# A change to a kernel

A Trainium2 kernel in raw Bass. Each change is traced through the code before it is run; then its result is given, and at the end why.

## The inputs

From the reference program:

~~~python
D_MODEL = 1024
BATCH = 1
SEQ = 512
DEPTH = 2
DEC_BATCH = 8
DEC_SEQ = 8
PAST_LEN = 2048
PAGE_SIZE = 128
N_A_LAYERS = DEPTH // 2
N_B_LAYERS = DEPTH - N_A_LAYERS
A_EXPAND = 128
A_HEADS = D_MODEL // A_EXPAND
A_DK = A_EXPAND
A_DV = D_MODEL // A_HEADS
A_CHUNK = 64
B_HEADS = 16
B_HEAD_DIM = D_MODEL // B_HEADS
Q_BLOCK = 128
D_FF = ((8 * D_MODEL // 3 + 255) // 256) * 256
RMS_EPS = 1e-6
MASK_VALUE = -1e30
MIN_F = 1e-30
kernel_name = 'hgrn2_fox_yoco_step'
F32 = jnp.float32
_drawn_inputs = setup_inputs
def setup_inputs(seed: int = 0) -> dict:
    key = jax.random.key(seed)
    ks = jax.random.split(key, 24)
    n_pages = PAST_LEN // PAGE_SIZE
    n_used = DEC_BATCH * n_pages
    n_pool = (5 * n_used + 3) // 4
    res = (2 * DEPTH) ** -0.5
    sd = D_MODEL ** -0.5
    def nrm(k, shape, s):
        return s * jax.random.normal(k, shape, F32)
    def gain(k, shape):
        return 1.0 + 0.05 * jax.random.normal(k, shape, F32)
    page_table = jax.random.permutation(ks[6], n_pool)[:n_used].reshape(DEC_BATCH, n_pages).astype(jnp.int32)
    return {
        'x_prompt': nrm(ks[0], (BATCH, SEQ, D_MODEL), 1.0),
        'x_sample': nrm(ks[1], (DEC_BATCH, DEC_SEQ, D_MODEL), 1.0),
        'state_hgrn': nrm(ks[2], (N_A_LAYERS, DEC_BATCH, A_HEADS, A_DK, A_DV), 0.5),
        'cache_k': nrm(ks[3], (n_pool, PAGE_SIZE, B_HEADS, B_HEAD_DIM), 1.0),
        'cache_v': nrm(ks[4], (n_pool, PAGE_SIZE, B_HEADS, B_HEAD_DIM), 1.0),
        'cache_logf': jax.nn.log_sigmoid(3.0 + jax.random.normal(ks[5], (n_pool, PAGE_SIZE, B_HEADS), F32)),
        'page_table': page_table,
        'a_norm': gain(ks[7], (N_A_LAYERS, D_MODEL)),
        'a_w_in': nrm(ks[8], (N_A_LAYERS, D_MODEL, 2 * A_HEADS * A_DK + 2 * A_HEADS * A_DV), sd),
        'a_lb': nrm(ks[9], (N_A_LAYERS, A_HEADS * A_DK), 0.5),
        'a_onorm': gain(ks[10], (N_A_LAYERS, A_DV)),
        'a_w_out': nrm(ks[11], (N_A_LAYERS, A_HEADS * A_DV, D_MODEL), sd * res),
        'kv_norm': gain(ks[12], (D_MODEL,)),
        'w_kvf': nrm(ks[13], (D_MODEL, 2 * B_HEADS * B_HEAD_DIM + B_HEADS), sd),
        'b_f': 3.0 + nrm(ks[14], (B_HEADS,), 0.1),
        'k_norm': gain(ks[15], (B_HEAD_DIM,)),
        'b_norm': gain(ks[16], (N_B_LAYERS, D_MODEL)),
        'b_wq': nrm(ks[17], (N_B_LAYERS, D_MODEL, B_HEADS * B_HEAD_DIM), sd),
        'q_norm': gain(ks[18], (N_B_LAYERS, B_HEAD_DIM)),
        'b_wo': nrm(ks[19], (N_B_LAYERS, B_HEADS * B_HEAD_DIM, D_MODEL), sd * res),
        'ffn_norm': gain(ks[20], (DEPTH, D_MODEL)),
        'w_gate_up': nrm(ks[21], (DEPTH, D_MODEL, 2 * D_FF), sd),
        'w_down': nrm(ks[22], (DEPTH, D_FF, D_MODEL), (D_FF ** -0.5) * res),
    }
def setup_inputs(seed=0):
    import zlib
    import numpy as np
    out = dict(_drawn_inputs(seed))
    spreads = {}
    factors = {'cache_logf': 2.934, 'a_onorm': 3.198, 'b_norm': 8.0, 'q_norm': 8.0}
    for name, (base, spread) in spreads.items():
        noise = np.random.default_rng([zlib.crc32(name.encode()), seed]).standard_normal(out[name].shape)
        drawn = base * np.exp(spread * noise) if base else spread * noise
        out[name] = __import__('jax').numpy.asarray(drawn.astype(out[name].dtype))
    for name, factor in factors.items():
        out[name] = (out[name] * factor).astype(out[name].dtype)
    return out
~~~

## The kernel

This version passes the check below. Parts that the changes do not touch are left out, as marked.

~~~python
from contextlib import ExitStack
import numpy as np
import concourse.bass as bass
from concourse import mybir
F32 = mybir.dt.float32
F32R = mybir.dt.float32r
I32 = mybir.dt.int32
ACT = mybir.ActivationFunctionType
ALU = mybir.AluOpType
AX = mybir.AxisListType
P = 128
D = 1024
KD = D // P
SEQ = 512
NB, NQ = 8, 8
# ... lines 16 to 19 left out
BH, DH = 16, 64
FF = 2816
KF = FF // P
PAGES, PAGE = 16, 128
PAST = PAGES * PAGE
# ... lines 25 to 35 left out
def shape_constants():
# ... lines 37 to 39 left out
    c = {
# ... lines 41 to 43 left out
        "c_headmean": (i[:, None] // DH == i[None, :] // DH) / DH,
# ... lines 45 to 52 left out
        "c_rowhead": np.tile(np.repeat(i[:, None] // NQ % 2 == np.arange(2)[None, :], DH, axis=1), (1, 2)),
# ... lines 54 to 62 left out
class Core:
# ... lines 64 to 67 left out
    def page(self, sp, b, p):
        at = b * PAGES + p
# ... lines 70 to 217 left out
def hgrn_layer(k, gain, next_weights):
    nc, ps = k.nc, k.ps
# ... lines 220 to 230 left out
    with ExitStack() as st:
# ... lines 232 to 261 left out
        with nc.Block() as block:
# ... lines 263 to 304 left out
            def _(pe):
# ... lines 306 to 321 left out
                def tile(out, a, b):
                    return pe.matmul(out, a, b, start=True, stop=True, skip_group_check=True)
                def scores(h):
                    kk, qq = keys[:, h % 2], q[:, h % 2]
                    pe.wait_ge(e["decayed"], h + 1)
                    pe.wait_ge(e["evicted"], UNITS * h + V + 1)
                    if h > 0:
                        if turns[h] == 6:
                            pe.wait_ge(e["logged"], h)
                        else:
                            pe.wait_ge(first.raw, 4)
                        pe.wait_ge(e["keyrows"], h)
                        pe.wait_ge(e["squared"], h)
                    for c in range(4):
                        pe.transpose(ps[:, turns[h], c * P:(c + 1) * P], v[:, c * P:(c + 1) * P], k.ident[:])
                        pe.transpose(ps[:, turns[h] + 1, c * P:(c + 1) * P], kd[:, c * P:(c + 1) * P], k.ident[:])
                    pe.transpose(ps[0:NS, 4, 384:512], v[:, SEQ:T], k.ident[:])
                    pe.transpose(ps[0:NS, 3, 384:512], kd[:, SEQ:T], k.ident[:]).then_inc(e["turned"], 1)
                    pe.wait_ge(e["even"], h + 1)
                    if h > 0:
                        pe.wait_ge(e["attended"], h)
                        pe.wait_ge(e["placed"], h)
                    for a in range(4):
                        for l in range(DIAG + 1):
                            for c in range(4):
                                cols = slice(a * P + 32 * c, a * P + 32 * (c + 1))
                                left, right = (kk, qq) if l == DIAG else (x[l], x[l])
                                at = a % 2 * 192 + l * 32
                                tile(ps[rows(c), 2 + a // 2, at:at + 32], left[:, cols], right[:, cols])
                        for c in (0, 2):
                            s = a * P + 32 * c
                            tile(ps[rows(c), 4, a * 96:a * 96 + 32], x[5][:, s:s + 32], x[5][:, s + 32:s + 64])
                        for c in (0, 1):
                            s = a * P + 32 * c
                            tile(ps[rows(c), 4, a * 96 + 32:a * 96 + 96], x[6][:, s:s + 32], x[6][:, a * P + 64:(a + 1) * P])
                    for l in range(SLEVELS + 1):
                        for c in range(2):
                            cols = slice(SEQ + 32 * c, SEQ + 32 * (c + 1))
                            left, right = (kk, qq) if l == SLEVELS else (x[l], x[l])
                            mm = tile(ps[rows(c), 2, 384 + l * 32:384 + (l + 1) * 32], left[:, cols], right[:, cols])
                    mm.then_inc(e["scored"], 1)
# ... lines 363 to 372 left out
                def outputs(h):
# ... lines 374 to 382 left out
                    for b in range(NB):
                        for r in (slice(0, 64), slice(64, P)):
                            mm = pe.matmul(ps[r, 5, b * NQ:(b + 1) * NQ], s0[:, b, r], qd[:, h % 2, SEQ + b * NQ:SEQ + (b + 1) * NQ],
                                           start=False, stop=True, skip_group_check=True)
# ... lines 387 to 404 left out
                for p in range(H):
# ... lines 406 to 409 left out
                    if p >= 1:
                        scores(p - 1)
# ... lines 412 to 420 left out
                scores(H - 1)
# ... lines 422 to 561 left out
            def _(dve):
                STEPS = LEVELS + 1
                def lower_bound():
                    dve.wait_ge(first.late, 16 * len(k.late_loads))
                    dve.tensor_scalar(k.qn8[:], k.qn[:], DH ** -0.5, None, ALU.mult)
# ... lines 567 to 702 left out
class PastDecay:
    TURN, SUM, SPILL, FETCH, STORE, NEW, STORE_NEW, SHIFT = 7, 9, 3, 5, 14, 11, 14, 17
    PAGES_AT = 20
    def __init__(self, k, pages, shift):
        self.k, self.pages, self.shift = k, pages, shift
        self.shifted, self.spilled = (k.sem("pd_" + n) for n in ("shifted", "spilled"))
        self.pages_loaded, self.gather, self.newloaded = (k.sem("pd_" + n) for n in ("pages", "gathered", "newloaded"))
# ... lines 710 to 712 left out
    def load_pages(self, sp):
        k = self.k
        sp.dma_start(self.pages[:], k.w["page_table"].rearrange("b p -> (b p)").unsqueeze(1)).then_inc(self.pages_loaded, 16)
    def fetch(self, pool):
        pool.wait_ge(self.pages_loaded, 16)
        pool.indirect_dma_start(self.gathered, None, self.k.w["cache_logf"].rearrange("n t h -> n (t h)"),
                                bass.IndirectOffsetOnAxis(ap=self.pages[:, 0:1], axis=0)).then_inc(self.gather, 16)
    def room(self, st, x_at):
# ... lines 721 to 725 left out
        self.off, self.lnew = k.sb(st, "pd_off", [P, PAGES + 1]), k.sb(st, "pd_lnew", [P, NQ])
# ... lines 727 to 747 left out
    def load_shift(self, sp):
        sp.wait_ge(self.newstored, 32)
        for c in range(4):
            for a in range(2):
                at = a * DH + c * 2 * NQ
# ... lines 753 to 822 left out
    def pool_new(self, pool):
# ... lines 824 to 834 left out
        pool.wait_ge(self.offset, PAGES + 1)
        pool.tensor_scalar(self.cnew[:, 0, :], tile[:, at], self.off[:, PAGES:PAGES + 1], None, ALU.subtract).then_inc(self.cum, 1)
# ... lines 837 to 843 left out
class Pages:
# ... lines 845 to 847 left out
    def __init__(self, k):
# ... lines 849 to 853 left out
        while len(self.order) < 2 * NB * PAGES:
            if n < NB * PAGES:
                self.order += [("k", n), ("k", n + 1)] if n % 2 == 0 else []
            self.order += [("v", m) for m in self.mixed_at(n)]
            n += 1
        self.index = {page: l for l, page in enumerate(self.order)}
    def mixed_at(self, n):
        last, lag = NB * PAGES, self.LAG
        if n < last:
            return [n - lag] if n >= lag else []
        return [m for m in (last - lag + 2 * (n - last), last - lag + 2 * (n - last) + 1) if m < last]
    def add(self, homes):
        self.homes += homes
    def home(self, which, m):
        return self.homes[self.index[which, m] % self.HOMES]
    def done(self, which, m):
        l = self.index[which, m]
        return self.loaded[l % self.HOMES], (l // self.HOMES + 1) * 16
    def load(self, sp, l, number=None):
        which, m = self.order[l]
        if number is None:
            number = self.number(sp, l)
        sp.dma_start(self.homes[l % self.HOMES], self.caches[which][bass.ds(number, 1)].rearrange("o t n -> t (o n)")
                     ).then_inc(self.loaded[l % self.HOMES], 16)
    def number(self, sp, l):
        _, m = self.order[l]
        return self.k.page(sp, m // PAGES, m % PAGES)
def attention(k, kf, qf, vrows, oT, past, pages, row_stored, room):
    nc, ps = k.nc, k.ps
    e = {n: k.sem("at_" + n) for n in (
        "const", "fixed", "selected", "filled", "scored", "saved", "mx", "max", "exp", "sum", "inv", "queries", "tailed",
        "vnew", "mixed", "om", "rload", "newrows", "selloaded", "headed")}
    u = {n: k.sem("pa_" + n) for n in (
        "const", "rounded", "ones", "qhigh", "khigh", "qlow", "klow", "rows", "scored", "max", "exp", "inv", "scaled", "mixed", "done")}
    copied = {n: k.sem("at_copied_" + n) for n in ("act", "dve")}
    nextw = {n: k.sem("at_next_" + n) for n in ("loaded", "high", "low")}
    G, C, J = 4, 4, KD
    KSTEPS, LAST = NB * PAGES, NB * PAGES + 11
    RING, KSLOTS = 3, 4
    MIX_BANK, UNIT_BANK, OUT_BANK = 5, 6, 7
    TILE, VW = 2 * 2 * NQ, 2 * P
    U, PR, PT = 8, 3, 2
    FIRST_UNIT, PAIR_STEPS = 20, 15
    TURN_LAG, MIX_LAG, OUT_LAG = 2, 4, 11
    def exp_step(c, half):
        return PAGES * (c + 1) + (2 + half if c < NB - 1 else 1)
    def prob_step(c, half):
        return PAGES * (c + 1) + (5 if c < NB - 1 else 2) + half
    mixed_last = {m // PAGES: n for n in range(LAST) for m in pages.mixed_at(n) if m % PAGES == PAGES - 1}
    def out_step(c):
        return mixed_last[c] + 1
    def unit_at(n, lag):
        j, i = divmod(n - lag - FIRST_UNIT, PAIR_STEPS)
        return U * j + i if 0 <= j < KD and i < U else None
    def mix_at(n):
        w = unit_at(n, MIX_LAG)
        return w // 2 if w is not None and w % 2 == 0 else None
    ring, ordinal = {}, {"act": {}, "dve": {}}
    def enter(entry, engine):
        ring[entry] = len(ring)
        ordinal[engine][ring[entry]] = len(ordinal[engine])
    for n in range(LAST + 2):
        if n < KSTEPS:
            enter(("key", n, 0), "act")
            enter(("key", n, 1), "dve")
# ... lines 919 to 926 stand in the diff
                    enter(("prob", c, 2 * half), "act")
                    enter(("prob", c, 2 * half + 1), "dve")
            if n == prob_step(c, 1):
                enter(("new", c), "dve")
# ... lines 931 to 936 stand in the diff
    def ring_bank(n):
        return ps[:, 2 + n % RING, :]
    def tile(c):
        return slice(TILE * c, TILE * (c + 1))
    at = [k.pages_at]
    def put(name, shape, dt=F32):
        size = 4
        for d in shape[1:]:
            size *= d
        first, at[0] = at[0], at[0] + (size + 31) // 32 * 32
        return nc.alloc_sbuf_tensor_at("at_" + name, shape, dt, offset=first)
    qa, ka = (put(n, [P, 2, SEQ], F32R) for n in ("qa", "ka"))
    qb, kb = (put(n, [DH + 4, 2, SEQ], F32R) for n in ("qb", "kb"))
    upr, upt = put("upr", [P, PR, SEQ]), put("upt", [P, PT, SEQ])
    assert at[0] >= k.pages_at + 4 * (2 * KF * P + D)
    causal_r, ident_r = put("causal_r", [P, P], F32R), put("ident_r", [P, P], F32R)
    unm, utot, uinv = (put(n, [P, U]) for n in ("unm", "utot", "uinv"))
    causal = upr[:, 0, 0:P]
    kt, pr, pp = put("kt", [P, KSLOTS, SEQ]), put("pr", [P, 2, PAST]), put("pp", [P, PAGES, P])
    qp = put("qp", [P, 2, J, TILE])
    rowr, sel, rowsel = put("rowr", [P, 2, SEQ], F32R), put("sel", [P, G, P]), put("rowsel", [P, G, P], F32R)
    rowl, rown = put("rowl", [2 * BH, P], F32R), put("rown", [2 * BH, NB, NQ], F32R)
    scausal, pickq, rowhead = put("scausal", [P, NQ]), put("pickq", [P, 2 * C * NQ]), put("rowhead", [P, VW])
    mx, tot, nm, total, inv = (put(n, [P, w]) for n, w in (("mx", G + 1), ("tot", 3), ("nm", 1), ("total", 1), ("inv", 2)))
    stail, ptail, om = put("stail", [P, NQ]), put("ptail", [P, NQ]), put("om", [P, VW])
    far = put("pages", [P, 2, D])
    assert at[0] <= nc.sbuf_top, (at[0], nc.sbuf_top)
    vn, ptt, headrow = room[0:NQ, 0:D], room[0:NQ, D:D + P], room[0:2 * BH, D + P:D + 2 * P]
    pages.add([far[:, 0, :], far[:, 1, :], vrows[:, 4, :]])
    assert len(pages.homes) == pages.HOMES
    sample = lambda flat: flat.rearrange("p (j n) -> p j n", j=KD)[:, :, SEQ:T]
    ks, qs = sample(kf), sample(qf)
    def packed(b, r):
        t = qp[DH * r:DH * (r + 1), b % 2]
        return bass.AP(t.tensor, t.offset + r * NQ, [list(t.ap[0]), [C * TILE + 2 * NQ, 2], [TILE, C], [1, NQ]])
    def query(b, r):
        return qs[DH * r:DH * (r + 1), :, b * NQ:(b + 1) * NQ].rearrange("p (a j) n -> p a j n", a=2)
    def pairs(rows, c):
# ... lines 975 to 979 left out
    with nc.Block() as block:
        @block.sync
        def _(sp):
            AHEAD = pages.HOMES // 2 + 2
            def page(l):
                number = pages.number(sp, l)
                if l >= pages.HOMES:
                    which, m = pages.order[l - pages.HOMES]
# ... lines 988 to 991 left out
                elif l == pages.HOMES - 1:
                    sp.wait_ge(row_stored, 128)
                pages.load(sp, l, number)
            def row(b):
                if b >= 2:
                    sp.wait_ge(e["scored"], PAGES * (b - 1))
                sp.dma_start(rowr[:, b % 2, :].bitcast(F32), k.neg_decay[b * BH:(b + 1) * BH].rearrange("h s (g n) -> (h s g) n", g=4)
                             ).then_inc(e["rload"], 16)
            def new_values(c):
                if c >= 1:
                    sp.wait_ge(e["mixed"], c * PAGES)
                sp.dma_start(vn, k.out["v_sample"][c].rearrange("q h d -> q (h d)")).then_inc(e["vnew"], 16)
            def unit_rows(j):
# ... lines 1005 to 1008 left out
                sp.dma_start(qb[DH + 2:DH + 4].bitcast(F32), k.cum_prompt[0:2, 2 * j:2 * j + 2]).then_inc(u["rows"], 16)
                sp.dma_start(kb[DH:DH + 2].bitcast(F32), k.cum_prompt[2:4, 2 * j:2 * j + 2]).then_inc(u["rows"], 16)
# ... lines 1011 to 1013 left out
            for l in range(pages.EARLY, pages.EARLY + 2):
# ... lines 1015 to 1017 left out
            for l in range(pages.EARLY + 2, pages.EARLY + 6):
# ... lines 1019 to 1025 left out
            for l in range(pages.EARLY + 6, pages.HOMES):
# ... lines 1027 to 1030 left out
            l = pages.HOMES
            for n in range(LAST + AHEAD):
                if n % PAGES == AHEAD + 1 and 2 <= n // PAGES + 1 < NB:
                    row(n // PAGES + 1)
# ... lines 1035 to 1039 left out
                while l < len(pages.order) and (l < pages.index["k", n // 2 * 2] if n < KSTEPS else True):
                    page(l)
                    l += 1
                    if n >= KSTEPS and pages.order[l - 1][1] % 2 == 1:
# ... lines 1044 to 1046 left out
        def _(pe):
# ... lines 1048 to 1050 left out
            def key(n, f):
                q, a = divmod(n, 2)
                if a == 0 and f == 0:
                    for p in range(2):
                        pe.wait_ge(*pages.done("k", 2 * q + p))
                x = ring["key", n, f]
                reuse(x)
                for i in range(2):
                    j = C * a + 2 * f + i
                    for p in range(2):
                        mm = pe.transpose(ring_bank(x)[:, (2 * i + p) * P:(2 * i + p + 1) * P],
                                          pages.home("k", 2 * q + p)[:, j * P:(j + 1) * P], k.ident[:])
                mm.then_inc(e["filled"], 1)
            def scores(n):
                b, group, a, half = n // PAGES, n // 4, n % 2, n // 2 % 2
                if n % 4 == 0 and group >= 2:
                    pe.wait_ge(e["saved"], group - 1)
                if n % PAGES == 0:
                    pe.wait_ge(e["queries"], 2 * b + 2)
                wait_copied(pe, ring["key", n, 0])
                wait_copied(pe, ring["key", n, 1])
                for c in range(C):
                    mm = pe.matmul(ps[tile(c), group % 2, half * 2 * P:(half + 1) * 2 * P], qp[:, b % 2, C * a + c, :],
                                   kt[:, (2 * n + c // 2) % KSLOTS, c % 2 * 2 * P:(c % 2 + 1) * 2 * P],
                                   start=n % 4 == 0, stop=False, skip_group_check=True)
                if n % 4 == 3:
                    if n % PAGES == 3:
                        pe.wait_ge(e["rload"], 16 * b + 16)
                        pe.wait_ge(e["selected"], 1)
                    mm = pe.matmul(ps[:, group % 2, :], rowsel[:, group % G, :], rowr[:, b % 2, :], start=False, stop=True,
                                   skip_group_check=True)
                mm.then_inc(e["scored"], 1)
            def tail(b):
                n = ring["tail", b]
                bank = ring_bank(n)
                reuse(n)
                if b == 0:
                    pe.wait_ge(e["const"], 48)
                    pe.wait_ge(e["newrows"], 32)
                    pe.wait_ge(e["fixed"], 2)
                pe.matmul(bank[:, 0:NQ], rowl[:], rown[:, b, :], start=True, stop=False, skip_group_check=True)
                pe.matmul(bank[:, 0:NQ], k.ident[:], scausal[:], start=False, stop=False, skip_group_check=True)
                for a in range(2):
                    for c in range(C):
                        mm = pe.matmul(bank[tile(c), 0:NQ], qp[:, b % 2, C * a + c, :], ks[:, C * a + c, b * NQ:(b + 1) * NQ],
                                       start=False, stop=a == 1, skip_group_check=True)
                mm.then_inc(e["filled"], 1)
# ... lines 1098 to 1108 left out
            def mix(m):
                c, p = divmod(m, PAGES)
                pe.wait_ge(*pages.done("v", m))
                if p == 0 and c > 0:
                    pe.wait_ge(e["om"], c)
                if p % 4 == 0:
                    wait_copied(pe, ring["prob", c, p // 4])
                rows = pages.home("v", m)
                for t in range(C):
                    out = ps[tile(t), MIX_BANK, 0:VW].rearrange("p (a n) -> p a n", a=2)
                    mm = pe.matmul(out, pp[:, p, tile(t)], pairs(rows, t), start=p == 0, stop=False, skip_group_check=True)
                if p == PAGES - 1:
                    wait_copied(pe, ring["new", c])
                    pe.wait_ge(e["vnew"], (c + 1) * 16)
                    for t in range(C):
                        out = ps[tile(t), MIX_BANK, 0:VW].rearrange("p (a n) -> p a n", a=2)
                        mm = pe.matmul(out, ptt[:, tile(t)], pairs(vn, t), start=False, stop=True, skip_group_check=True)
                mm.then_inc(e["mixed"], 1)
            def pick(c):
                n = ring["pick", c]
                pe.wait_ge(e["om"], c + 1)
                reuse(n)
                for a in range(2):
                    mm = pe.matmul(ring_bank(n)[:, a * C * NQ:(a + 1) * C * NQ], om[:, a * P:(a + 1) * P],
                                   pickq[:, a * C * NQ:(a + 1) * C * NQ], start=True, stop=True)
                mm.then_inc(e["filled"], 1)
            def unit_score(w):
                j, a, i = unit(w)
                n = width(w)
                if w == 0:
                    pe.wait_ge(u["rounded"], 2)
                if w % U == 0:
                    pe.wait_ge(u["rows"], 32 * j + 32)
                    pe.wait_ge(u["qhigh"], 4 * j + 4)
                    pe.wait_ge(u["khigh"], 4 * j + 4)
                    pe.wait_ge(u["qlow"], 2 * j + 2)
                    pe.wait_ge(u["klow"], 2 * j + 2)
                if w > 0:
                    pe.wait_ge(u["exp"], w)
                out = ps[:, UNIT_BANK, 0:n]
                pe.matmul(out, qa[:, a, i * P:(i + 1) * P], ka[:, a, 0:n], start=True, stop=False)
                pe.matmul(ps[:, UNIT_BANK, i * P:n], ident_r[:], causal_r[:], start=False, stop=False)
                pe.matmul(out, qb[:, a, i * P:(i + 1) * P], kb[:, a, 0:n], start=False, stop=True).then_inc(u["scored"], 1)
            def unit_turn(w):
                n = ring["unit", w]
                pe.wait_ge(u["scaled"], w + 1)
                reuse(n)
                for c in range(width(w) // P):
                    mm = pe.transpose(ring_bank(n)[:, c * P:(c + 1) * P], upr[:, w % PR, c * P:(c + 1) * P], k.ident[:])
                mm.then_inc(e["filled"], 1)
            def unit_mix(t):
                j, _, i = unit(2 * t)
                if i == 0 and j > 0:
                    pe.wait_ge(u["done"], j)
# ... lines 1163 to 1185 stand in the diff
                            probabilities(c, 2 * half)
# ... lines 1187 to 1199 stand in the diff
                x = ring["key", n, 0]
                act.wait_ge(e["filled"], x + 1)
                if n >= 2:
                    act.wait_ge(e["scored"], n - 1)
                act.activation(kt[:, 2 * n % KSLOTS, :], ring_bank(x), ACT.Copy).then_inc(copied["act"], 1)
            def save(group):
                b, g = divmod(group, G)
                act.wait_ge(e["scored"], 4 * group + 4)
                if b >= 2:
                    act.wait_ge(e["filled"], ring["prob", b - 2, g] + 1)
                act.activation(pr[:, b % 2, g * SEQ:(g + 1) * SEQ], ps[:, group % 2, :], ACT.Identity, bias=past.shift[:, b:b + 1]
                               ).then_inc(e["saved"], 1)
            def exponentials(c, half):
                if half == 0:
                    act.wait_ge(e["max"], c + 1)
                    if c > 0:
                        act.wait_ge(e["sum"], c)
                        act.wait_ge(e["filled"], ring["new", c - 1] + 1)
                    act.activation(ptail[:], stail[:], ACT.Exp, bias=nm[:, 0:1], accum_out=tot[:, 2:3]).then_inc(e["exp"], 1)
                rows = pr[:, c % 2, half * D:(half + 1) * D]
                act.activation(rows, rows, ACT.Exp, bias=nm[:, 0:1], accum_out=tot[:, half:half + 1]).then_inc(e["exp"], 1)
            def probability(c, g):
                n = ring["prob", c, g]
                act.wait_ge(e["filled"], n + 1)
                if c > 0:
                    act.wait_ge(e["mixed"], (c - 1) * PAGES + 4 * g + 4)
                act.activation(pp[:, 4 * g:4 * g + 4, :], ring_bank(n).rearrange("p (a n) -> p a n", a=4), ACT.Copy
                               ).then_inc(copied["act"], 1)
            def query_high(j):
                if j == 0:
                    act.wait_ge(row_stored, 128)
                else:
                    act.wait_ge(u["scored"], U * j)
                for a in range(2):
                    own = slice(DH * a, DH * (a + 1))
                    for out in (qa[own, a, :], qb[0:DH, a, :]):
                        act.activation(out, qf[own, j * T:j * T + SEQ], ACT.Copy).then_inc(u["qhigh"], 1)
            def unit_exponential(w):
                n = width(w)
                act.wait_ge(u["max"], w + 1)
                if w >= PR:
                    act.wait_ge(e["filled"], ring["unit", w - PR] + 1)
                if w >= U:
                    act.wait_ge(u["inv"], w - U + 1)
                act.activation(upr[:, w % PR, 0:n], ps[:, UNIT_BANK, 0:n], ACT.Exp, bias=unm[:, w % U:w % U + 1],
                               accum_out=utot[:, w % U:w % U + 1]).then_inc(u["exp"], 1)
            def unit_copy(w):
                n, x = width(w), ring["unit", w]
                act.wait_ge(e["filled"], x + 1)
                if w >= PT:
                    act.wait_ge(u["mixed"], (w - PT) // 2 + 1)
                act.activation(upt[:, 0, 0:n], ring_bank(x)[:, 0:n], ACT.Copy).then_inc(copied["act"], 1)
            def output(j):
                act.wait_ge(u["mixed"], 4 * j + 4)
                act.activation(oT[:, j * T:j * T + SEQ], ps[:, OUT_BANK, :], ACT.Copy).then_inc(u["done"], 1)
            act.wait_ge(past.shifted, 128)
            for n in range(LAST + 2):
                if n < KSTEPS:
                    key(n)
                if n == 0:
                    act.wait_ge(e["selloaded"], 16)
                    act.activation(rowsel[:], sel[:], ACT.Copy).then_inc(e["selected"], 1)
                if n == 2:
                    act.wait_ge(e["headed"], 16)
                    act.activation(rowl[:], headrow, ACT.Copy).then_inc(e["fixed"], 1)
                if n % 4 == 0 and 4 <= n <= KSTEPS:
                    save(n // 4 - 1)
                for c in range(NB):
                    for half in range(2):
                        if n == exp_step(c, half):
                            exponentials(c, half)
                w = unit_at(n, 1)
                if w is not None:
                    unit_exponential(w)
                w = unit_at(n, TURN_LAG)
                if w is not None and w % 2 == 0:
                    unit_copy(w)
                for c in range(NB):
                    for half in range(2):
                        if n == prob_step(c, half):
                            probability(c, 2 * half)
                j, i = divmod(n - FIRST_UNIT, PAIR_STEPS)
                if i == OUT_LAG and 0 <= j < KD:
                    output(j)
                if n == FIRST_UNIT - 8:
                    query_high(0)
                    act.wait_ge(u["const"], 16)
                    act.activation(causal_r[:], causal, ACT.Copy).then_inc(u["rounded"], 1)
                    act.activation(ident_r[:], k.ident[:], ACT.Copy).then_inc(u["rounded"], 1)
                if i == U + 1 and 0 <= j < KD - 1:
                    query_high(j + 1)
            act.wait_ge(nextw["loaded"], 16)
            act.wait_ge(u["scored"], U * KD)
            act.activation(k.ring[1][:, 0:KD, :], k.ring[0][:, 0:KD, :], ACT.Copy).then_inc(nextw["high"], 1)
        @block.gpsimd
        def _(pool):
            raw, high, low = (r[:, 0:KD, :] for r in k.ring)
            pool.wait_ge(row_stored, 128)
            for rows in (qb, kb):
                pool.memset(rows[DH:DH + 4].bitcast(F32), 1.0).then_inc(u["ones"], 1)
            for j in range(KD):
                if j > 0:
                    pool.wait_ge(u["scored"], U * j)
                for a in range(2):
                    own, other = slice(DH * a, DH * (a + 1)), slice(DH * (1 - a), DH * (2 - a))
                    for rows in (own, other):
                        pool.tensor_copy(ka[rows, a, :], kf[own, j * T:j * T + SEQ]).then_inc(u["khigh"], 1)
                for a in range(2):
                    own, other = slice(DH * a, DH * (a + 1)), slice(DH * (1 - a), DH * (2 - a))
                    pool.wait_ge(u["khigh"], 4 * j + 2 * a + 2)
                    pool.tensor_tensor(kb[0:DH, a, :], kf[own, j * T:j * T + SEQ], ka[own, a, :].bitcast(F32), ALU.subtract
                                       ).then_inc(u["klow"], 1)
                    pool.wait_ge(u["qhigh"], 4 * j + 2 * a + 1)
                    pool.tensor_tensor(qa[other, a, :], qf[own, j * T:j * T + SEQ], qa[own, a, :].bitcast(F32), ALU.subtract
                                       ).then_inc(u["qlow"], 1)
            pool.wait_ge(nextw["high"], 1)
            pool.wait_ge(u["mixed"], 4 * KD)
            pool.tensor_tensor(low, raw, high.bitcast(F32), ALU.subtract).then_inc(nextw["low"], 1)
        @block.vector
        def _(dve):
            def key(n):
                x = ring["key", n, 1]
                dve.wait_ge(e["filled"], x + 1)
                if n >= 2:
                    dve.wait_ge(e["scored"], n - 1)
                dve.tensor_copy(kt[:, (2 * n + 1) % KSLOTS, :], ring_bank(x)).then_inc(copied["dve"], 1)
            def group_max(group):
                b, g = divmod(group, G)
                dve.wait_ge(e["saved"], group + 1)
                dve.tensor_reduce(mx[:, g:g + 1], pr[:, b % 2, g * SEQ:(g + 1) * SEQ], AX.X, ALU.max).then_inc(e["mx"], 1)
            def maximum(c):
                dve.wait_ge(e["mx"], G * c + G)
                dve.wait_ge(e["tailed"], 2 * c + 2)
# ... lines 1333 to 1335 left out
            def tail(b):
                n = ring["tail", b]
                dve.wait_ge(e["filled"], n + 1)
                if b > 0:
                    dve.wait_ge(e["exp"], 3 * b)
                dve.tensor_scalar(stail[:], ring_bank(n)[:, 0:NQ], past.shift[:, b:b + 1], None, ALU.add).then_inc(e["tailed"], 1)
                dve.wait_ge(e["tailed"], 2 * b + 1)
                dve.tensor_reduce(mx[:, G:G + 1], stail[:], AX.X, ALU.max).then_inc(e["tailed"], 1)
                dve.wait_ge(e["tailed"], 2 * b + 2)
                dve.sem_inc(copied["dve"], 1)
            def queries(b):
                if b >= 2:
                    dve.wait_ge(e["scored"], PAGES * (b - 1))
                for r in range(2):
                    dve.tensor_copy(packed(b, r), query(b, r)).then_inc(e["queries"], 1)
            def probability(c, g):
                n = ring["prob", c, g]
                dve.wait_ge(e["filled"], n + 1)
                if c > 0:
                    dve.wait_ge(e["mixed"], (c - 1) * PAGES + 4 * g + 4)
                dve.tensor_copy(pp[:, 4 * g:4 * g + 4, :], ring_bank(n).rearrange("p (a n) -> p a n", a=4)
                                ).then_inc(copied["dve"], 1)
            def new_probabilities(c):
                n = ring["new", c]
                dve.wait_ge(e["filled"], n + 1)
                if c > 0:
                    dve.wait_ge(e["mixed"], c * PAGES)
# ... lines 1363 to 1370 left out
            def outputs(c):
                dve.wait_ge(e["inv"], c + 1)
                dve.wait_ge(e["mixed"], (c + 1) * PAGES)
# ... lines 1374 to 1382 left out
                n, s = width(w), slice(w % U, w % U + 1)
                dve.wait_ge(u["scored"], w + 1)
                if w >= U:
                    dve.wait_ge(u["exp"], w - U + 1)
                dve.tensor_reduce(unm[:, s], ps[:, UNIT_BANK, 0:n], AX.X, ALU.max, negate=True).then_inc(u["max"], 1)
            def unit_scale(w):
                n, s = width(w), slice(w % U, w % U + 1)
                dve.wait_ge(u["exp"], w + 1)
                if w >= U:
                    dve.wait_ge(u["scaled"], w - U + 1)
                dve.reciprocal(uinv[:, s], utot[:, s]).then_inc(u["inv"], 1)
                dve.wait_ge(u["inv"], w + 1)
                dve.tensor_scalar(upr[:, w % PR, 0:n], upr[:, w % PR, 0:n], uinv[:, s], None, ALU.mult).then_inc(u["scaled"], 1)
            def unit_copy(w):
                n, x = width(w), ring["unit", w]
                dve.wait_ge(e["filled"], x + 1)
                if w >= PT:
                    dve.wait_ge(u["mixed"], (w - PT) // 2 + 1)
                dve.tensor_copy(upt[:, 1, 0:n], ring_bank(x)[:, 0:n]).then_inc(copied["dve"], 1)
            dve.memset(qp[:], 0.0).then_inc(e["fixed"], 1)
            dve.wait_ge(e["fixed"], 1)
            queries(0)
            dve.wait_ge(past.shifted, 128)
            for n in range(LAST + 2):
                w = unit_at(n, 1)
                if w is not None:
                    unit_max(w)
                for c in range(NB):
                    if n == out_step(c):
                        outputs(c)
                if n < KSTEPS:
                    key(n)
                if n % 4 == 1 and 5 <= n <= KSTEPS + 1:
                    group_max(n // 4 - 1)
                    if n % PAGES == 1:
                        maximum(n // PAGES - 1)
                if w is not None:
                    unit_scale(w)
# ... lines 1421 to 1428 stand in the diff
                            probability(c, 2 * half + 1)
                    if n == prob_step(c, 1):
                        new_probabilities(c)
                        sums(c)
# ... lines 1433 to 1438 stand in the diff
                    queries(n // PAGES + 1)
class Split:
    def __init__(self, k, oT, high, low):
        self.k, self.o, self.high, self.low = k, oT[:].rearrange("p (k n) -> p k n", n=T), high, low
        self.rounded, self.rest = k.sem("sr_high"), k.sem("sr_low")
    def scalar(self, act):
        for f in range(KD):
            act.activation(self.high[:, f, :], self.o[:, f, :], ACT.Copy).then_inc(self.rounded, 1)
    def vector(self, dve):
        for f in range(KD):
            dve.wait_ge(self.rounded, f + 1)
            dve.tensor_tensor(self.low[:, f, :], self.o[:, f, :], self.high[:, f, :].bitcast(F32), ALU.subtract).then_inc(self.rest, 1)
def trunk(k, name, gains, layer, w_first, split=None, heads=None, ready=0, begun=0, small=None, spilled=False):
    nc, ps, gain = k.nc, k.ps, gains[f"ffn{layer}"]
    e = {n: k.sem(f"{name}_{n}") for n in (
        "weighed", "high", "low", "used", "freed", "streamed", "squared", "added", "summed", "logged", "rstd", "xhigh", "xlow",
        "gated", "silu", "scaled", "mixed", "product", "fhigh", "flow")}
    loaded = [k.sem(f"{name}_loaded{s}") for s in range(2)]
    restored = [k.sem(f"{name}_restored{f}") for f in range(KD)] if spilled else []
    CHUNKS = 2
    UNITS = [("o", f) for f in range(KD)] + [(g, i) for i in range(KF) for g in "gu"] + [
        ("d" if c < CHUNKS - 1 else "D", f) for f in range(KD) for c in range(CHUNKS)]
    TAIL = len(UNITS)
    if heads:
        UNITS += [("f", 0)] + [(g, j) for g in "qkv" for j in range(KD)]
    N = len(UNITS)
    at = {u: n for n, u in enumerate(UNITS)}
    outputs = [n for n in range(N) if UNITS[n][0] != "d"]
    place = {n: m for m, n in enumerate(outputs)}
    KW = KF // CHUNKS
    sources = {"o": (w_first, 0), "g": (k.w["w_gate_up"][layer], 0), "u": (k.w["w_gate_up"][layer], FF),
               "d": (k.w["w_down"][layer], 0), "D": (k.w["w_down"][layer], 0),
               "f": (k.w["w_kvf"], 2 * D), "q": (k.w["b_wq"][0], 0), "k": (k.w["w_kvf"], 0), "v": (k.w["w_kvf"], D)}
    sh, sl = k.fh[:, 0:KD, :], k.fh[:, KD:2 * KD, :]
    def kind(n):
        return UNITS[n][0] if 0 <= n < N else ""
    def width(n):
        return BH if kind(n) == "f" else P
# ... lines 1477 to 1486 left out
    with ExitStack() as st:
        sb = lambda n, shape, dt=F32: k.sb(st, f"{name}_{n}", shape, dt)
        wraw, wh, wl = k.ring
        if small is None:
# ... lines 1491 to 1766 left out
class AttentionInputs:
    def __init__(self, k, row_stored, past, pages):
        self.k, self.row_stored, self.past, self.pages = k, row_stored, past, pages
        fh, fl = k.fh_plain, k.fl_plain
        self.kf, self.qf = fh[:, 0:KD * T], fh[:, KD * T:2 * KD * T]
        self.vrows, self.krows = (fl[:, i * 5 * D:(i + 1) * 5 * D].rearrange("p (c n) -> p c n", c=5) for i in range(2))
# ... lines 1773 to 1801 left out
    def past_transfers(self, sp, n, xlow, squared):
# ... lines 1803 to 1813 left out
        if n == past.PAGES_AT:
            sp.wait_ge(past.stored, 32)
            for l in range(Pages.EARLY):
                self.pages.load(sp, l)
# ... lines 1818 to 1836 left out
    def row_stores(self, sp, used, units):
# ... lines 1838 to 1845 left out
        store("v", self.vrows, 0, e["valrows"])
        store("k", self.krows, 0, e["keyrows"])
        sp.wait_ge(used, units)
        store("v", self.vrows, 1, e["valrows"])
# ... lines 1850 to 1863 left out
        k, e, ps = self.k, self.e, self.k.ps
# ... lines 1865 to 1922 left out
    def scalar(self, act, n):
        k, e, ps, sq, c4 = self.k, self.e, self.k.ps, self.sq, self.c4
# ... lines 1925 to 1964 left out
        if self.value(n - 1):
            j = self.units[n - 1][1]
            act.wait_ge(e["valturned"], j + 1)
            act.activation(self.vrows[:, 0:4, j * P:(j + 1) * P], ps[:, 6, :].rearrange("p (c n) -> p c n", c=4), ACT.Copy)
            act.activation(self.vrows[0:NS, 4, j * P:(j + 1) * P], ps[0:NS, 7, 0:P], ACT.Copy).then_inc(e["valrows"], 1)
# ... lines 1970 to 1988 left out
        k, e, ps, c4 = self.k, self.e, self.k.ps, self.c4
# ... lines 1990 to 2029 left out
OUTS = [("y_prompt", (1, SEQ, D)), ("y_sample", (NB, NQ, D)), ("hgrn_prompt", (1, 1, H, P, P)),
        ("k_prompt", (1, SEQ, BH, DH)), ("v_prompt", (1, SEQ, BH, DH)), ("logf_prompt", (1, SEQ, BH)),
        ("hgrn_sample", (1, NB, H, P, P)), ("k_sample", (NB, NQ, BH, DH)), ("v_sample", (NB, NQ, BH, DH)),
        ("logf_sample", (NB, NQ, BH))]
def program(nc, a, outs):
    with ExitStack() as stack:
# ... lines 2036 to 2039 left out
        k.ps = stack.enter_context(nc.psum_tensor("ps", [P, 8, 512], F32))
# ... lines 2041 to 2056 left out
        k.table = sb("table", [1, NB * PAGES], I32)
# ... lines 2058 to 2061 left out
        for half in range(2):
            k.late_loads += [(k.qn[half * DH:(half + 1) * DH, :], a["q_norm"][0].rearrange("(p o) -> p o", o=1)),
                             (k.kn[half * DH:(half + 1) * DH, :], a["k_norm"].rearrange("(p o) -> p o", o=1))]
# ... lines 2065 to 2068 left out
        with ExitStack() as wide:
            k.fh, k.fh_plain = k.both(wide, "f_h", [P, KF, T])
            with ExitStack() as ring:
# ... lines 2072 to 2080 left out
                pages = Pages(k)
                pages.add(blocks(k.xT[:].rearrange("p k n -> p (k n)"), 4) + blocks(k.fh_plain[:, 2 * KD * T:], 3) + blocks(spare, 3))
                heads = AttentionInputs(k, row_stored, past, pages)
# ... lines 2084 to 2086 left out
            attention(k, heads.kf, heads.qf, heads.vrows, oT, past, pages, row_stored, spare[:, 3 * D:])
# ... lines 2088 to 2111 left out
~~~

## The check

Each version is built for the chip and then run in the instruction-level simulator with its race detector on. The run must end, and the outputs must be finite and agree with the reference within bounds. A version can fail by a data race, a semaphore race, a deadlock, NaN or inf, wrong values, a read of memory that it has not written, or a refusal by the build. The simulator fills memory that was never written with NaN and refuses most reads of bytes that still belong to an earlier tile.

## Change 1, to the kernel above

~~~diff
--- before.py
+++ after.py
@@ -919,8 +919,6 @@
         w = unit_at(n, TURN_LAG)
         if w is not None:
             enter(("unit", w), "act" if w % 2 == 0 else "dve")
-        if n < KSTEPS and n % PAGES == 12:
-            enter(("tail", n // PAGES), "dve")
         for c in range(NB):
             for half in range(2):
                 if n == prob_step(c, half):
@@ -931,6 +929,8 @@
         for c in range(NB):
             if n == out_step(c):
                 enter(("pick", c), "dve")
+        if n < KSTEPS and n % PAGES == 12:
+            enter(("tail", n // PAGES), "dve")
     def wait_copied(eng, n):
         name = "act" if n in ordinal["act"] else "dve"
         eng.wait_ge(copied[name], ordinal[name][n] + 1)
@@ -1163,23 +1163,16 @@
                 for a in range(2):
                     wait_copied(pe, ring["unit", 2 * t + a])
                 for c in range(i + 1):
-                    for a in range(2):
-                        mm = pe.matmul(ps[DH * a:DH * (a + 1), OUT_BANK, i * P:(i + 1) * P],
-                                       vrows[:, c, (2 * j + a) * DH:(2 * j + a + 1) * DH], upt[:, a, c * P:(c + 1) * P],
-                                       start=c == 0, stop=c == i, skip_group_check=True)
+                    for q in range(4):
+                        mm = pe.matmul(ps[tile(q), OUT_BANK, i * P:(i + 1) * P], vrows[:, c, 2 * j * DH + TILE * q:2 * j * DH + TILE * (q + 1)],
+                                       upt[:, q // 2, c * P:(c + 1) * P], start=c == 0, stop=c == i, skip_group_check=True)
                 mm.then_inc(u["mixed"], 1)
             for n in range(LAST + 2):
                 if n < KSTEPS:
                     key(n, 0)
                     key(n, 1)
-                if 1 <= n <= KSTEPS:
-                    scores(n - 1)
-                if mix_at(n) is not None:
-                    unit_mix(mix_at(n))
                 if unit_at(n, TURN_LAG) is not None:
                     unit_turn(unit_at(n, TURN_LAG))
-                if n < KSTEPS and n % PAGES == 12:
-                    tail(n // PAGES)
                 for c in range(NB):
                     for half in range(2):
                         if n == prob_step(c, half):
@@ -1187,13 +1180,19 @@
                             probabilities(c, 2 * half + 1)
                     if n == prob_step(c, 1):
                         new_probabilities(c)
-                for m in pages.mixed_at(n):
-                    mix(m)
                 for c in range(NB):
                     if n == out_step(c):
                         pick(c)
                 if unit_at(n, 0) is not None:
                     unit_score(unit_at(n, 0))
+                if n < KSTEPS and n % PAGES == 12:
+                    tail(n // PAGES)
+                for m in pages.mixed_at(n):
+                    mix(m)
+                if mix_at(n) is not None:
+                    unit_mix(mix_at(n))
+                if 1 <= n <= KSTEPS:
+                    scores(n - 1)
         @block.scalar
         def _(act):
             def key(n):
@@ -1421,8 +1420,6 @@
                 w = unit_at(n, TURN_LAG)
                 if w is not None and w % 2 == 1:
                     unit_copy(w)
-                if n < KSTEPS and n % PAGES == 12:
-                    tail(n // PAGES)
                 for c in range(NB):
                     for half in range(2):
                         if n == prob_step(c, half):
@@ -1433,6 +1430,8 @@
                 for c in range(NB):
                     if n == out_step(c):
                         finish(c)
+                if n < KSTEPS and n % PAGES == 12:
+                    tail(n // PAGES)
                 if n == 0:
                     queries(1)
                 if n % PAGES == 4 and 2 <= n // PAGES + 1 < NB:
~~~

### Trace

1. The diff by hunk.
 - Ring order: `("tail", b)` moves after the prob, new and pick entries of its step; numbers and banks `2 + n % RING` change accordingly.
 - `unit_mix`: two 64-row matmuls become four 32-row ones, on `ps[tile(q), OUT_BANK]`, `vrows` and `upt[:, q // 2]`.
 - PE loop: `scores(n - 1)`, `unit_mix`, `tail` and `mix` move behind `unit_turn`, the probability turns, `pick` and `unit_score`. Order is now key, turn, probs, new, pick, unit_score, tail, mix, unit_mix, scores.
 - DVE loop: `tail` moves after `finish`.

2. Does the new `unit_mix` compute the same rows? `TILE = 2*2*NQ` = 32. For j=0: q=0 writes rows 0-31 from vrows columns 0-31 with upt 0; q=1 rows 32-63, upt 0; q=2 rows 64-95 from columns 64-95, upt 1; q=3 rows 96-127, upt 1. The old form gave head a rows 64a to 64a+63 from columns 64(2j+a). These are the same products. Each tile writes one quadrant, and `start=c == 0` clears bits per bank × quadrant, as the Trainium skill's PSUM page says. With block i the bits of older columns are cleared, not their data, and those columns are finished. One increment on the last matmul is enough, since matmuls complete in program order (TensorE page). Correct.

3. Do the ring orders agree? The table now enters key, unit, prob, new, pick, tail. PE fills in that order, and DVE copies in key, unit, prob, new, finish, tail order. At n=12 the entries are key0, key1, tail; n=12 has no other entry, unit work starting at 20. At n=28 (tail 1), unit 6 precedes tail 1 on PE and in the table. The ordinals match the `copied` counts.

4. Is `qp` still protected? `queries(b)` for b ≥ 2 waits `scored >= 16(b-1)`. For b=2 that is 16, whose last increment is scores(15), in PE step 16; tail(0) runs in step 12, before it. Closed.

5. Can key copies stall now that scores come last? `key(n)` on Scalar and Vector waits `scored >= n - 1`. For n=22 that is 21, given by scores(20) in PE step 21, a step earlier. So ring slots reused inside step 22 (prob 2 over key(22,0)) can be released. Closed.

6. Which waits need the current step's scores? On Scalar: `if n % 4 == 0 and 4 <= n <= KSTEPS: save(n // 4 - 1)`, with `act.wait_ge(e["scored"], 4 * group + 4)`. At n=24, group=5 and the wait is 24. The increments are one per `scores`, so the 24th is scores(23), issued by PE at step n=24 as its very last action.

7. Does PE wait, earlier in step 24, on anything Scalar does after that save? `unit_at(24, 0)`: divmod(4, 15) = (0, 4), so w=4. `unit_score(4)` has `if w > 0: pe.wait_ge(u["exp"], w)`, needing 4. The fourth exp increment comes from `unit_exponential(3)`. Scalar calls it with `unit_at(n, 1)`: divmod(3, 15) gives 3 at n=24. In Scalar's step 24 the order is `key(24)`, `save(5)`, then `unit_exponential(3)`.

8. The cycle: PE step 24 stands in unit_score(4) for exp 4; Scalar stands in save(5) for scored 24; scores(23) is behind unit_score(4) on PE. Scalar's queue is strict FIFO, so unit 3's exponential cannot pass the save. Could another increment satisfy either? `u["exp"]` is raised only in unit_exponential, and `e["scored"]` only in `scores`. In the old order scores(23) came ahead of unit_score(4), so the loop did not exist.

9. Is there an earlier stop? Step 20 has w=0 and no exp wait. Steps 21 to 23 have n%4 ≠ 0, so Scalar has no save there. unit_turn(0) at 22 needs scaled 1, from DVE step 21, where `group_max(4)` needs saved 5; that save waits scored 20, from PE step 20. The turns in step 24 need scaled 3, from exp 3 in Scalar's step 23. These pass. The bodies of `probabilities` and `new_probabilities` are left out, so their own waits cannot be traced, though nothing printed stops them.

10. Is a race likely before step 24? Score banks 0 and 1 still wait `saved`; UNIT_BANK still has the exp and max chain; `tail` keeps its DVE waits. `mix` and `pick` stay tied by `om` and `mixed`. No access there loses a wait.

11. Weighing: the four-tile mix and ring renumbering hold. The cycle at n=24 depends on program order alone, so it is met on every schedule. The forecast is a deadlock among PE and Scalar, around scores(23), save(5), exponential 3 and unit_score(4).

Verdict before the run: it deadlocks (chance of passing: 3 in 100).

### Result

The version deadlocked.

~~~text
DeadlockException: Deadlock detected!
simulate(): machine quiescent with 43 timeline(s) still parked — deadlock:
  core 0 I-16564: parked on SemWait { wait: SyncWait { sync_type: semaphore, id: 213, ant_name: Some("pa_exp"), wait_mode: sem_ge_imm, wait_value: Some(4), wait_reg: None }, receive_overhead_ns: 29 }
  core 0 I-20462: parked on SemWait { wait: SyncWait { sync_type: semaphore, id: 187, ant_name: Some("at_scored"), wait_mode: sem_ge_imm, wait_value: Some(24), wait_reg: None }, receive_overhead_ns: 8 }
  core 0 I-21336: parked on SemWait { wait: SyncWait { sync_type: semaphore, id: 211, ant_name: Some("pa_scored"), wait_mode: sem_ge_imm, wait_value: Some(8), wait_reg: None }, receive_overhead_ns: 35 }
[cut]
~~~

## Trying a fix

Step 8: `pa_exp` 4 is unit_score(4), `at_scored` 24 is save(5). `scores` must precede `unit_score`. The same slip recurs at n=54: new(2) likely reuses unit 18's slot, whose copy waits for `u["mixed"]` 9 from unit_mix(8), now behind it; `unit_mix` must precede the probability turns.

~~~diff
--- before.py
+++ after.py
@@ -1174,4 +1174,6 @@
                 if unit_at(n, TURN_LAG) is not None:
                     unit_turn(unit_at(n, TURN_LAG))
+                if mix_at(n) is not None:
+                    unit_mix(mix_at(n))
                 for c in range(NB):
                     for half in range(2):
@@ -1184,4 +1186,6 @@
                     if n == out_step(c):
                         pick(c)
+                if 1 <= n <= KSTEPS:
+                    scores(n - 1)
                 if unit_at(n, 0) is not None:
                     unit_score(unit_at(n, 0))
@@ -1190,8 +1194,4 @@
                 for m in pages.mixed_at(n):
                     mix(m)
-                if mix_at(n) is not None:
-                    unit_mix(mix_at(n))
-                if 1 <= n <= KSTEPS:
-                    scores(n - 1)
         @block.scalar
         def _(act):
~~~

scores(23) now raises `scored` to 24 before unit_score(4) waits, so save(5) and exponential 3 can proceed. unit_mix(8) needs only copies from steps 52 and 53, so unit 18's copy can free its slot before new(2). Each moved call keeps its waits, and the ring order stays. The remaining risk is a left-out wait on the sync queue or in `probabilities` that needs the later `mix`; the printed counts show none, so a pass is likely. Chance of passing: 85 in 100.

The patched version passed the check.

The run confirms that the patched order finishes with correct values; no chip ran it. It cures the printed cycle. It gives up part of the change: `scores` again precedes `unit_score`, and `unit_mix` the probability turns. Scalar's `save`, moved behind `unit_exponential`, was another place for the first fault. The `unit_mix` hunk rests on the left-out body of `reuse` and was not tested alone. The try's "needs only copies from steps 52 and 53" is too narrow: if unit 16 is its pair's block 0, `unit_mix(8)` also waits for `u["done"]` 2, which `output(1)` raises in Scalar's step 46, before these copies.

## Why change 1 failed

In a cycle of in-order queues, a producer's call must not stand behind a wait that can end only after that call. Before the change, PE issued `scores(n - 1)` before `unit_score` and `unit_mix` before the probability turns, which protected both places. The second case follows the same rule: a slot's reuse waits for a copy out of it, so what frees that copy's target must be issued first. That case likely rests on `reuse`, whose body is left out.

The rule comes from the code plus the skill pages: ScalarE is strict FIFO, and TensorE pulls only LDWEIGHTS ahead while matmuls keep program order. A chip would be expected to hang on the same waits (not run).

The trace in hindsight. The forecast of a deadlock was right, and steps 6 to 8 decided it. Step 1 errs in saying that ring numbers and banks change, and step 11 repeats it as a renumbering. A tail is entered only at n % 16 = 12 below 128, while the prob and new entries fall at n % 16 = 5 or 6, or at 130 and 131. The pick entries do not meet a tail step either: `mix(0)` cannot come before the first probability turn at 21 and the last `mix` comes by step 138, which puts each pick at n % 16 = 5 or 6, or in the last steps. The ring table is therefore the same before and after the move.

The recounts in steps 3, 5 and 9 hold: unit 6 at n=28, a wait of 21 for `key(22)`, scaled 3 for the turn at 24. The run reached `unit_score(4)`, which settles the doubt of step 9 about an earlier stop. The trace stopped at the first cycle and did not follow the moved `unit_mix` to step 54, where the second cycle likely waited.

The failing run stopped before the first `unit_mix`, which comes at the end of step 24, so it did not test step 2. It reached step 24 and reported a deadlock and no race, as step 10 expected. The passing run of the patched version bears out the four-matmul `unit_mix` values of step 2 and showed no race, though with `scores` and `unit_mix` in other places than step 10 reviewed.

To carry over. When an engine's calls are reordered inside a software-pipelined step, list for each moved call the waits of other engines that need its increment, and check whether such a wait stands ahead, directly or through further engines, of something the moved call's engine now needs first. Go on past the first cycle found, since a later step can hold another.
